# A change to a kernel

A Trainium2 kernel in raw Bass. Each change is traced through the code before it is run; then its result is given, and at the end why.

## The inputs

From the reference program:

~~~python
D_MODEL = 1024
BATCH = 1
SEQ = 256
DEPTH = 4
N_MIXERS = 3
HEAD_DIM = 64
RMS_EPS = 1e-6
NSA_HEADS = 16
NSA_GROUPS = 4
NSA_REP = NSA_HEADS // NSA_GROUPS
NSA_KV = NSA_GROUPS * HEAD_DIM
CMP_BLOCK = 32
CMP_STRIDE = 16
CMP_HIDDEN = 256
SLC_BLOCK = 64
SLC_TOPK = 16
WINDOW = 512
WIN_QBLOCK = 128
NSA_Q_CHUNK = 64
NSA_IN = NSA_HEADS * HEAD_DIM + 6 * NSA_KV + 3 * NSA_HEADS
NSA_SPLITS = [NSA_HEADS * HEAD_DIM + i * NSA_KV for i in range(7)]
MOBA_HEADS = 16
MOBA_BLOCK = 256
MOBA_TOPK = 3
MOBA_Q_CHUNK = 32
CONV_WIDTH = 3
D_FF = -(-8 * D_MODEL // (3 * 256)) * 256
DEPTH_2 = 2
MEM_LEN = 256
N_MIXERS_2 = 2
N_LAYERS_A = (DEPTH_2 + 1) // 2
N_LAYERS_B = DEPTH_2 // 2
MEM_HEADS = 4
MEM_HEAD_DIM = 128
MEM_W = MEM_HEADS * MEM_HEAD_DIM
CHUNK = 128
A_WIDTH = D_MODEL
A_GROUPS = 8
A_GROUP_DIM = A_WIDTH // A_GROUPS
MLA_HEADS = 8
Q_LORA = 512
KV_LORA = 256
NOPE_DIM = 128
ROPE_DIM = 64
V_DIM = 128
QK_DIM = NOPE_DIM + ROPE_DIM
ROPE_BASE = 10000.0
Q_BLOCK = 128
def setup_inputs(seed=0):
    out = dict(first_inputs(seed))
    for name, value in second_inputs(seed + 1).items():
        if name != "x":
            out[name + "_2"] = value
    return out
def setup_inputs(seed=0):
    import zlib
    import numpy as np
    out = dict(_drawn_inputs(seed))
    spreads = {}
    factors = {'mem_norm_g_2': 3.344,
     'mem_qn_g_2': 4.887,
     'mem_kn_g_2': 3.466,
     'a_ln_b_2': 2.711,
     'b_q_norm_g_2': 3.79,
     'b_qn_g_2': 3.256,
     'b_kn_g_2': 5.362,
     'moe_b_group_2': 3.065,
     'moe_b_expert_2': 3.12}
    for name, (base, spread) in spreads.items():
        noise = np.random.default_rng([zlib.crc32(name.encode()), seed]).standard_normal(out[name].shape)
        drawn = base * np.exp(spread * noise) if base else spread * noise
        out[name] = __import__('jax').numpy.asarray(drawn.astype(out[name].dtype))
    for name, factor in factors.items():
        out[name] = (out[name] * factor).astype(out[name].dtype)
    return out
~~~

## The kernel

This version passes the check below. Parts that the changes do not touch are left out, as marked.

~~~python
import math
from contextlib import ExitStack
import concourse.bass as bass
import numpy as np
from concourse import mybir
from concourse.alu_op_type import AluOpType as ALU
F32 = mybir.dt.float32
F32R = mybir.dt.float32r
BF16 = mybir.dt.bfloat16
I32 = mybir.dt.int32
ACT = mybir.ActivationFunctionType
AX = mybir.AxisListType.X
P = 128
T = 2
S = T * P
D = 1024
KD = D // P
PIECE = 2048
# ... lines 19 to 30 left out
MLA_H, NOPE, ROPE, VD = 8, 128, 64, 128
# ... lines 32 to 40 left out
class Tally:
    def __init__(self):
        self.piece = 0
        self.fill = 0
        self.at = 0
        self.readers = [[]] * 4
# ... lines 47 to 52 stand in the diff
        self.norm = 0
        self.heads = 0
        self.h = 0
        self.outputs = 0
        self.halves = False
# ... lines 58 to 61 left out
    def flip_reader(self, act_fill_read, dve_fill_read):
        self.turn += 1
        if self.turn % 2:
            self.act_f += 1
# ... lines 66 to 71 stand in the diff
        self.dve_z += 0 if gelu else 1
        self.chunk_free.append((self.act_z, self.dve_z))
def build(nc, a, out):
    ctx = ExitStack()
    with ctx:
# ... lines 77 to 90 left out
        xh = sb("xh", [P, 12, S], F32R)
        xl = sb("xl", [P, 12, S], F32R)
# ... lines 93 to 136 left out
        gT = sb("gT", [P, P])
# ... lines 138 to 141 left out
        gqr = sb("gqr", [P, ROPE])
        gkr = sb("gkr", [P, ROPE])
        mbias = sb("mbias", [P, 2, 36])
        wr = z[:, :, 2608:2608 + KD * 36].rearrange("p i (k n) -> p i k n", k=KD)
        wrhl = sb("wrhl", [P, 2, KD, 72], F32R)
        wrh, wrl = wrhl[:, :, :, 0:36], wrhl[:, :, :, 36:72]
# ... lines 148 to 219 left out
        cosb = sb("cosb", [P, T, ROPE // 2])
# ... lines 221 to 232 left out
        split_tail = sem("split_tail")
# ... lines 234 to 238 left out
        h_ready = sem("h_ready")
# ... lines 240 to 252 left out
        dve_step = sem("dve_step")
# ... lines 254 to 259 left out
        small_loaded = sem("small_loaded")
# ... lines 261 to 267 left out
        router_heads = sem("router_heads")
        router_split = sem("router_split")
        angles_ready = sem("angles_ready")
        sines_ready = sem("sines_ready")
# ... lines 272 to 342 left out
            return x[:, 0:8, :].rearrange("p a b -> p (a b)")
        def over(ap, shape, *at):
# ... lines 345 to 350 stand in the diff
                j = i // 3
                h_src = lambda t, k: h[:, t, k * P:(k + 1) * P]
# ... lines 353 to 357 left out
                if i % 3 == 0:
# ... lines 359 to 367 left out
                    e["gemm_in"](w_in, 0, KD, [(1536, 358)], zdst, at={2: lambda: e["nsa_gelu"](j)})
                    e["nsa_queries"](j)
# ... lines 370 to 376 stand in the diff
                    e["gemm_in"](a["moba_w_in"][0], 0, KD, [(2048, 512)], zdst)
                    e["moba_flips"](1)
                    e["moba"](a["moba_w_in"][0], (2560, 512), zdst)
                    e["prep"](lambda t, k: o_src(t, 6 + k), 2, None, "o", first=6)
                    e["gemm_out"](a["moba_w_out"][0], KD, begun=True)
                else:
# ... lines 383 to 386 left out
                    e["gemm_in"](a["conv_w_in"][0], 0, KD, [(512, 512)], zdst, between=lambda: e["conv"](0))
                    e["gemm_out"](a["conv_w_out"][0], KD, first=8, between=lambda: e["conv"](1))
                e["prep"](h_src, KD, G_FFN + 8 * i, "h")
                e["stats"](lambda t: h[:, t, :], D)
                e["glu"](11, lambda u, w, k0: a[("ffn_w_gate", "ffn_w_up")[w]][i, k0 * P:(k0 + 4) * P, bass.ds(u * FF, FF)]
# ... lines 392 to 398 stand in the diff
            e["stats"](lambda t: h[:, t, :], D)
            e["final_norm"]()
            e["gemm_in"](a["w_mem_kv_2"], 0, KD, [(0, 512)], lambda t, c, w: z[:, t, 1536 + c:1536 + c + w], back=2)
            e["gemm_in"](a["w_mem_kv_2"], 0, KD, [(512, 512)], lambda t, c, w: mv[:, t, c - 512:c - 512 + w], back=2,
                         between=lambda: e["norm_memory_keys"]())
            for i in range(2):
                e["prep"](h_src, KD, G_N1 + 8 * i, "h")
                e["stats"](lambda t: h[:, t, :], D)
                if i == 0:
# ... lines 408 to 410 left out
                    e["gemm_in"](a["a_w_in_2"][0], 0, KD, [(2048, 512)], zdst, between=lambda: e["gmlp_values"]())
                    e["gemm_in"](a["a_w_in_2"][0], 0, KD, [(0, 512)], zdst, gelu=True, between=lambda: e["gmlp_queries"]())
# ... lines 413 to 533 left out
        def flips_of_pairs(src, col, dst, n, first=0):
# ... lines 535 to 580 left out
        def plan_in(w, k0, K, chunks, dst, gelu=False, back=1, defer=False, between=None, pick=None, at={}):
# ... lines 582 to 592 left out
        nothing = lambda *x, **y: None
# ... lines 594 to 596 left out
        walk(plan | dict(gemm_in=plan_in, gemm_out=lambda w, K, **_: width_of.extend([PIECE] * (K // 2)),
                         glu=lambda units, *x, **_: width_of.extend([PIECE] * (3 * units)),
# ... lines 599 to 607 left out
        def _(sp):
            c = Tally()
            def load(n, dsts, srcs):
                wait(sp, tail_made, raw_last[n] + 1)
                for dst, src in zip(dsts, srcs):
                    sp.dma_start(dst, src).then_inc(piece_loaded[raw_slot[n]], 16)
            def gemm_in(w, k0, K, chunks, dst, gelu=False, back=1, defer=False, between=None, pick=None, at={}):
                kp = min(K, 4)
                m = kp // 2
                for c0, width in chunks:
                    for k in range(0, K, kp):
                        slot = raw_at(c.piece)[:, 0:kp * width].rearrange("p (k n) -> p k n", k=kp)
                        if pick:
                            slot = slot.rearrange("p k (n x) -> p k n x", x=P)
                            src = pick(w)[:, k:k + kp]
                        else:
                            src = w.rearrange("(k p) n -> p k n", p=P)[:, k:k + kp, c0:c0 + width]
                        load(c.piece, [slot[:, 0:m], slot[:, m:kp]], [src[:, 0:m], src[:, m:kp]])
                        c.piece += 1
            def gemm_out(w, K, first=0, between=None, begun=False):
                for k in range(0, K, 2):
                    slot = raw_at(c.piece).rearrange("p (k n) -> p k n", k=2)
                    load(c.piece, [slot[:, i, :] for i in range(2)],
# ... lines 631 to 637 stand in the diff
                        sp.dma_start(to[:, :, w, :], up(u, w, k0).rearrange("(k p) n -> p k n", p=P))\
                            .then_inc(piece_loaded[slot], 16)
                def down_piece(u, slot):
                    to = raw[:, slot, :].rearrange("p (k n) -> p k n", k=2)
                    for j in range(2):
                        sp.dma_start(to[:, j, :], down(u, j)).then_inc(piece_loaded[slot], 16)
                n = c.piece
                for i in range(2):
                    sp.wait_ge(tail_made, n + i - RING + 1)
                    gate_up_piece(0, 4 * i, (n + i) % RING)
                if loaded:
                    loaded()
                n += 2
                with sp.Fori(1, units) as u:
                    m = 3 * u + (n - 3)
                    sp.wait_ge(tail_made, m - RING + 1)
                    gate_up_piece(u, 0, n % RING)
                    sp.wait_ge(tail_made, m - RING + 2)
                    gate_up_piece(u, 4, (n + 1) % RING)
                    sp.wait_ge(tail_made, m - RING + 3)
                    down_piece(u - 1, (n + 2) % RING)
                n += 3 * (units - 1)
                sp.wait_ge(tail_made, n - RING + 1)
                down_piece(units - 1, n % RING)
                c.piece = n + 1
                c.h += 4
# ... lines 664 to 679 left out
            def late_setup():
                g = rows[:, 0, :]
                for at, src, n in ((G_FFN, a["norm_ffn"], 32), (G_N1, a["norm1_g_2"], 16),
                                   (G_N2, a["norm2_g_2"], 16), (G_CQ, a["b_q_norm_g_2"], 4),
                                   (G_CQ + 4, a["b_kv_norm_g_2"], 2)):
                    sp.dma_start(g[at:at + n, :], src.rearrange("l (k p) -> (l k) p", p=P)).then_inc(rows_loaded, 16)
                for at, src, n in ((G_MQ, a["mem_qn_g_2"], 2), (G_MK, a["mem_kn_g_2"], 2),
                                   (G_BQ, a["b_qn_g_2"][:, 0:NOPE], 1), (G_BK, a["b_kn_g_2"][:, 0:NOPE], 1),
                                   (G_BS, a["a_b_s_2"][0], 8)):
                    sp.dma_start(g[at:at + n, :], src).then_inc(rows_loaded, 16)
# ... lines 690 to 692 left out
                for at, src in ((R_POSK, a["nsa_cmp_pos_k"]), (R_POSV, a["nsa_cmp_pos_v"])):
                    sp.dma_start(g[at:at + 32, :], src.rearrange("l (j i) d -> (l j) (i d)", i=2)).then_inc(rows_loaded, 16)
            def final_norm():
                c.h += 2
            def load_memory():
# ... lines 698 to 701 left out
                for dst, src in ((final_gain, a["norm_final"].rearrange("(o n) -> o n", o=1)),
                                 (ln_gain, a["a_ln_g_2"]), (ln_bias, a["a_ln_b_2"])):
                    sp.dma_start(dst, src.broadcast_to([P, D])).then_inc(wide_loaded, 16)
# ... lines 705 to 733 left out
            wait(sp, h_ready, c.h)
# ... lines 735 to 737 left out
        def _(pe):
# ... lines 739 to 750 left out
            def four(blocks, m, free):
                for s, v in c.readers[c.at]:
                    pe.wait_ge(s, v)
                for q, b in enumerate(blocks):
                    ins = nc.tensor.transpose(bank[4 + c.at][0:m, q * P:(q + 1) * P], b, ident[:, :])
                ins.then_inc(fill_ready, 1)
                c.readers[c.at] = free
                c.fill += 1
                c.at = (c.at + 1) % 4
            def prep(src, K, gain, source, first=0):
# ... lines 761 to 766 left out
                    pe.wait_ge(dve_z_read, c.dve_z)
                elif source == "o":
# ... lines 769 to 780 stand in the diff
                nc.tensor.matmul(y, x0, cols(head), start=start, stop=False)
                nc.tensor.matmul(y, x0, cols(tail), start=False, stop=False)
# ... lines 783 to 788 left out
            def chunk_piece(k0, K, k, width, rows=range(4), at={}):
                kp = min(K, 4)
                pair = 2 * (c.chunk % 2)
                pe.wait_ge(tail_made, c.piece + 1)
                s = c.piece % RING
                for kk in rows[0:kp]:
# ... lines 795 to 802 stand in the diff
                                    xl[:, x, t * P:(t + 1) * P],
                                    lambda r: r[:, s, kk * width:(kk + 1) * width],
                                    k + kk == 0, k + kk == K - 1)
                if kk == kp - 1:
                    ins.then_inc(piece_used, 1)
                    c.piece += 1
            def gemm_in(w, k0, K, chunks, dst, gelu=False, back=1, defer=False, between=None, pick=None, at={}):
                for c0, width in chunks:
                    chunk_bank_free()
                    for k in range(0, K, min(K, 4)):
                        chunk_piece(k0, K, k, width, at=at)
                        if between and not k:
                            between()
                    c.chunk_read(gelu)
            def early_tiles(f, b, ready):
                for s, v in ready:
# ... lines 819 to 824 stand in the diff
                c.fill += 1
                c.split += 1
            def out_half(k, t):
                pe.wait_ge(split_tail, c.split_base + (3 if k == 0 else k // 2 + 1))
                pe.wait_ge(tail_made, c.piece + 1)
                s = c.piece % RING
                for kk in range(2):
                    for hf in range(2):
                        ins = three(bank[2 * t + hf][:, :], xh[:, k + kk, t * P:(t + 1) * P], xl[:, k + kk, t * P:(t + 1) * P],
                                    lambda r: r[:, s, kk * 1024 + hf * 512:kk * 1024 + hf * 512 + 512], k + kk == 0, False)
# ... lines 835 to 843 left out
            def gemm_out(w, K, first=0, between=None, begun=False):
# ... lines 845 to 848 left out
                for k in range(4 if begun else 0, K, 2):
                    pe.wait_ge(split_tail, c.split_base + k // 2 + 1)
# ... lines 851 to 857 left out
                    elif between and not k:
                        late = (c.chunk - 1) % 2
                        order = [(kk, t, hf) for t in (1 - late, late) for kk in range(2) for hf in range(2)]
                    for i, (kk, t, hf) in enumerate(order):
# ... lines 862 to 864 left out
                        x = (first + k + kk) % 12
                        ins = three(bank[2 * t + hf][:, :], xh[:, x, t * P:(t + 1) * P],
                                    xl[:, x, t * P:(t + 1) * P],
                                    lambda r: r[:, s, kk * 1024 + hf * 512:kk * 1024 + hf * 512 + 512],
                                    k + kk == 0, k + kk == K - 1)
                        if final and kk == 1 and i < 7:
                            ins.then_inc(output_ready, 1)
                    ins.then_inc(piece_used, 1)
                    c.piece += 1
                    if between and not k:
# ... lines 875 to 884 stand in the diff
                                        lambda r: r[:, slot, kk * 512:(kk + 1) * 512], k0 + kk == 0, k0 + kk == KD - 1)
                    ins.then_inc(piece_used, 1)
# ... lines 887 to 893 left out
                def down_piece(slot, first, final):
# ... lines 895 to 897 left out
                    for i, (j, t, hf) in enumerate(order):
# ... lines 899 to 906 left out
                                               stop=final and j == 1, skip_group_check=True)
                        if final and j == 1 and i < 7:
# ... lines 909 to 915 stand in the diff
                base = c.piece
                def unit(u, first):
# ... lines 918 to 1174 left out
            def moe(i):
                v0, c0 = c.unit, c.piece
                y0 = 8 * i
# ... lines 1178 to 1184 stand in the diff
                def scores():
                    pe.wait_ge(router_copied, i + 1)
# ... lines 1187 to 1353 left out
            walk(dict(setup=setup, late_setup=late_setup, last_setup=nothing, prep=prep, stats=stats, gemm_in=gemm_in, gemm_out=gemm_out, glu=glu,
                      load_memory=nothing, norm_memory_keys=norm_memory_keys, memory_keys=memory_keys, nsa_blocks=nsa_blocks,
# ... lines 1356 to 1362 left out
        def _(act):
            c = Tally()
            def make_head(n, width):
                act.wait_ge(piece_loaded[raw_slot[n]], 32 * raw_turn[n])
                wait(act, piece_used, n - RING + 1)
                nc.scalar.activation(head[:, n % RING, 0:width], raw_at(n)[:, 0:width], ACT.Copy).then_inc(head_made, 1)
# ... lines 1369 to 1380 left out
            def setup():
# ... lines 1382 to 1387 left out
                nc.scalar.activation(gT[:, 0:EARLY], bank[0][:, 0:EARLY], ACT.Copy).then_inc(gains_ready, 1)
                act.wait_ge(gains_ready, 1)
            def late_setup():
# ... lines 1391 to 1397 stand in the diff
                nc.scalar.activation(sinb[:, :, :], ang[:, 0, :, :], ACT.Sin)
                nc.scalar.activation(cosb[:, :, :], ang[:, 0, :, :], ACT.Sin, scale=0.5).then_inc(sines_ready, 1)
            def prep(src, K, gain, source, first=0):
                if not first:
# ... lines 1402 to 1417 stand in the diff
                    c.at = (c.at + 1) % 4
                    c.split += 1
# ... lines 1420 to 1422 left out
            def stats(src, width):
                wait(act, h_ready, c.h)
                for t in range(T):
                    n = T * c.norm + t
                    wait(act, squares, n - 1)
                    nc.scalar.activation(junk[:, t, 0:width], src(t), ACT.Square, accum_out=ss[:, n:n + 1]).then_inc(squares, 1)
                c.norm += 1
            def chunk_out(norm, chunk, dst, gelu):
# ... lines 1431 to 1434 left out
                for t in range(T if gelu else 1):
                    r = T * norm + t
                    y = dst(t, c0, width)
                    nc.scalar.activation(y, as_dst(bank[pair + t][:, 0:width], y), ACT.Gelu if gelu else ACT.Copy, scale=rstd[:, r:r + 1]).then_inc(act_z_read, 1)
# ... lines 1439 to 1454 left out
            def early_heads(f, b):
                def run():
                    act.wait_ge(fill_ready, c.fill + 1)
                    nc.scalar.activation(xh[:, 2 * f:2 * f + 2, :], bank[b][:, :].rearrange("p (k s) -> p k s", k=2), ACT.Copy)\
                        .then_inc(split_head, 1)
                    c.fill += 1
                    c.split += 1
                return run
            def gemm_out(w, K, first=0, between=None, begun=False):
                for k in range(2 if begun else 0, K, 2):
                    step()
                    if between and k == (2 if begun else 0):
                        between()
# ... lines 1468 to 1474 stand in the diff
                    for t in range(T):
                        nc.scalar.activation(sil[:, t, :], bank[first + t][:, 0:FF], ACT.Silu,
                                             scale=rstd[:, r + t:r + t + 1]).then_inc(silu_done, 1)
                def gated_heads(v):
                    for t in range(T):
                        act.wait_ge(gatedT, 2 * v + (t + 1))
                        nc.scalar.activation(ah[:, :, t * P:(t + 1) * P],
                                             bank[6 + t][:, 0:2 * P].rearrange("p (j s) -> p j s", j=2),
                                             ACT.Copy).then_inc(gated_head, 1)
                def head_of(u, m):
                    act.wait_ge(piece_loaded[m % RING], 32 * u + 32 * (m // RING + 1))
                    act.wait_ge(piece_used, 3 * u + (m - RING + 1))
# ... lines 1487 to 1492 stand in the diff
                base = c.piece
                def unit(u, more):
                    m = base - 3
                    head_of(u, m + 2)
                    gated_heads(u + (v0 - 1))
                    head_of(u, m + 3)
                    act.wait_ge(piece_used, 3 * u + (m + 2))
                    silu(u)
                    if more:
                        head_of(u, m + 4)
                with act.Fori(1, units - 1) as u:
                    unit(u, True)
                unit(units - 1, base + 3 * (units - 1) + 1 < len(width_of))
                c.piece = base + 3 * (units - 1)
                gated_heads(v0 + units - 1)
                step()
                c.unit += units
                c.h += 4
# ... lines 1511 to 1521 left out
            def attend(part, jobs, beside={}):
                units = units_of(jobs)
                for i in range(len(units) + 3):
# ... lines 1525 to 1539 left out
                    if 2 <= i < len(units) + 2:
# ... lines 1541 to 1543 left out
                        nc.scalar.activation(probsT_of(u)[:, 0:w], bank[4 + u % 2][:, 0:w], ACT.Copy).then_inc(probT_copied, 1)
# ... lines 1545 to 1560 left out
            def nsa_compress(j):
# ... lines 1562 to 1564 left out
                nc.scalar.activation(position_row, bank[7][HD:HD + 1, :], ACT.Copy).then_inc(position_copied, 1)
# ... lines 1566 to 1706 left out
            def moe(i):
# ... lines 1708 to 1720 left out
                def gated_heads(n):
# ... lines 1722 to 1725 left out
                    else:
                        b = spot(n, 0)
                        nc.scalar.activation(ah[:, :, b * P:(b + 1) * P],
                                             bank[6 + b][:, 0:2 * P].rearrange("p (j s) -> p j s", j=2),
                                             ACT.Copy).then_inc(gated_head, 1)
                def y_heads(s):
                    last = last_of(s)
                    act.wait_ge(piece_used, c0 + 3 * last + 5 if last < N_EXPERT - 1 else c0 + 3 * N_EXPERT)
                    for hf in range(2):
                        nc.scalar.activation(rows_of(row_h, xh, s)[:, hf * 512:(hf + 1) * 512],
                                             bank[2 * (s % 2) + hf][:, :], ACT.Copy).then_inc(y_head, 1)
                act.wait_ge(router_sums, i + 1)
                nc.scalar.activation(lgT[0:72, :], bank[0][0:72, 0:S], ACT.Copy).then_inc(router_copied, 1)
# ... lines 1739 to 1791 left out
            walk(dict(setup=setup, late_setup=late_setup, last_setup=last_setup, prep=prep, stats=stats, gemm_in=gemm_in, gemm_out=gemm_out, glu=glu,
                      load_memory=nothing, norm_memory_keys=norm_memory_keys, memory_keys=memory_keys, nsa_blocks=nsa_blocks,
# ... lines 1794 to 1800 left out
        def _(dve):
# ... lines 1802 to 1806 left out
            def link(ins):
                count(ins)
                dve.wait_ge(dve_step, steps[0])
            def make_tail(n, width):
                dve.wait_ge(head_made, n + 1)
                s = n % RING
                nc.vector.tensor_tensor(tail[:, s, 0:width], raw_at(n)[:, 0:width], head[:, s, 0:width].bitcast(F32),
                                        ALU.subtract).then_inc(tail_made, 1)
# ... lines 1815 to 1822 left out
                c.owed -= 1
            def setup():
# ... lines 1825 to 1834 stand in the diff
                link(nc.vector.scalar_tensor_tensor(qkg[:, 2:3], gT[:, G_BQ:G_BQ + 1], float(QK) ** -0.5,
                                                    gT[:, G_BK:G_BK + 1], ALU.mult, ALU.mult))
                link(nc.vector.tensor_scalar(gqr[:, :], gqr[:, :], float(QK) ** -0.5 * float(HD) ** 0.5, None, ALU.mult))
                dve.wait_ge(consts_made, 2)
                posf = r1[:, 0, :]
                link(nc.vector.tensor_copy(posf, posi[:, :]))
                for t in range(T):
                    link(nc.vector.tensor_scalar(ang[:, 0, t, :], freq[:, :], r1[:, 0, t:t + 1], None, ALU.mult))
                magic = 1.5 * 2.0 ** 23
                link(nc.vector.tensor_scalar(ang[:, 1, :, :], ang[:, 0, :, :], 1.0 / (2 * math.pi), magic, ALU.mult, ALU.add))
                link(nc.vector.tensor_scalar(ang[:, 1, :, :], ang[:, 1, :, :], magic, None, ALU.subtract))
                part1 = 6.28125
                part2 = math.floor((2 * math.pi - part1) * 2 ** 22) / 2 ** 22
                part3 = 2 * math.pi - part1 - part2
                for part in (part1, part2, part3):
                    link(nc.vector.scalar_tensor_tensor(ang[:, 0, :, :], ang[:, 1, :, :], -part, ang[:, 0, :, :],
# ... lines 1851 to 1873 stand in the diff
                    c.at = (c.at + 1) % 4
                    c.split += 1
# ... lines 1876 to 1878 left out
            def stats(src, width):
                n = T * c.norm
                dve.wait_ge(squares, n + T)
                nc.vector.tensor_scalar(var[:, n:n + T], ss[:, n:n + T], 1.0 / width, EPS, ALU.mult, ALU.add)\
# ... lines 1883 to 1910 left out
            def add_residual():
                for hf in range(2):
                    for t in range(T):
# ... lines 1914 to 1919 left out
                        nc.vector.tensor_tensor(x, x, bank[2 * t + hf][:, :], ALU.add).then_inc(h_ready, 1)
                c.h += 4
            def early_tails(f, b):
                def run():
                    dve.wait_ge(split_head, c.split + 1)
                    nc.vector.tensor_tensor(xl[:, 2 * f:2 * f + 2, :], bank[b][:, :].rearrange("p (k s) -> p k s", k=2),
                                            xh[:, 2 * f:2 * f + 2, :].bitcast(F32), ALU.subtract).then_inc(split_tail, 1)
                    c.fill += 1
                    c.split += 1
                return run
            def gemm_out(w, K, first=0, between=None, begun=False):
                for k in range(2 if begun else 0, K, 2):
                    step()
# ... lines 1933 to 1939 stand in the diff
                    for t in range(T):
                        k = rstd[:, r + t:r + t + 1]
                        dve.wait_ge(silu_done, 2 * u + (2 * v0 + t + 1))
                        nc.vector.scalar_tensor_tensor(actb[:, t, :], bank[first + t][:, FF:2 * FF], k, sil[:, t, :],
                                                       ALU.mult, ALU.mult).then_inc(gated, 1)
                def gated_tails(v):
                    for t in range(T):
                        dve.wait_ge(gated_head, 2 * v + (t + 1))
                        x = ah[:, :, t * P:(t + 1) * P].bitcast(F32)
                        nc.vector.tensor_tensor(al[:, :, t * P:(t + 1) * P],
                                                bank[6 + t][:, 0:2 * P].rearrange("p (j s) -> p j s", j=2), x,
                                                ALU.subtract).then_inc(gated_tail, 1)
                def tail_of(u, m):
                    dve.wait_ge(head_made, 3 * u + (m + 1))
                    s = m % RING
# ... lines 1955 to 1961 stand in the diff
                    m = base - 3
                    tail_of(u, m + 2)
                    gated_tails(u + (v0 - 1))
                    tail_of(u, m + 3)
                    gate_unit(u)
                    if more:
                        tail_of(u, m + 4)
                with dve.Fori(1, units - 1) as u:
                    unit(u, True)
                unit(units - 1, base + 3 * (units - 1) + 1 < len(width_of))
                c.piece = base + 3 * (units - 1)
                gated_tails(v0 + units - 1)
                step()
                c.unit += units
                add_residual()
# ... lines 1977 to 2081 left out
            def nsa(j, w, chunk, dst):
# ... lines 2083 to 2118 left out
                def output(m):
                    def run():
# ... lines 2121 to 2124 left out
                        nc.vector.tensor_tensor(x, x, bank[2 + m % 2][:, :], ALU.add).then_inc(cmp_out_copied, 1)
# ... lines 2126 to 2152 left out
            def conv_taps(half):
# ... lines 2154 to 2156 left out
                four = range(4 * half, 4 * half + 4)
# ... lines 2158 to 2166 left out
            def conv(half):
# ... lines 2168 to 2173 left out
                for f in range(2 * half, 2 * half + 2):
                    y = kT[:, 8 + 2 * f:10 + 2 * f, :]
                    x = (2 * f + 8) % 12
                    dve.wait_ge(split_head, c.split + 1)
                    nc.vector.tensor_tensor(xl[:, x:x + 2, :], y, xh[:, x:x + 2, :].bitcast(F32),
                                            ALU.subtract).then_inc(split_tail, 1)
                    c.split += 1
            def final_norm():
                dve.wait_ge(rstd_ready, c.norm)
                dve.wait_ge(wide_loaded, 48)
                for t in range(T):
                    n = T * (c.norm - 1) + t
                    nc.vector.scalar_tensor_tensor(h[:, t, :], h[:, t, :], rstd[:, n:n + 1], final_gain,
                                                   ALU.mult, ALU.mult).then_inc(h_ready, 1)
                c.h += 2
            def gmlp_norms():
# ... lines 2190 to 2196 left out
                nc.vector.tensor_scalar(lnr[:, :], mvar[:, :, 1], EPS, None, ALU.add).then_inc(ln_var, 1)
# ... lines 2198 to 2293 left out
            def moe(i):
# ... lines 2295 to 2303 left out
                def row_tail(t):
                    dve.wait_ge(row_heads, T * i + t + 1)
                    nc.vector.tensor_tensor(row_l[:, t, :, :], h[:, t, :].rearrange("q (p k) -> q k p", k=KD),
                                            row_h[:, t, :, :].bitcast(F32), ALU.subtract).then_inc(row_tails, 1)
# ... lines 2308 to 2415 left out
                def weigh_slots():
# ... lines 2417 to 2422 left out
                    nc.vector.tensor_tensor(cw[:, 1, :, :], cw[:, 1, :, :], cw[:, 0, :, :], ALU.subtract).then_inc(weights_ready, 1)
                def slot_tail(k):
                    dve.wait_ge(slot_heads, KD * i + k + 1)
                    nc.vector.scalar_tensor_tensor(slot_xl[:, k, :], bank[7][:, :], gN2[:, i, k:k + 1],
                                                   slot_xh[:, k, :].bitcast(F32), ALU.mult, ALU.subtract).then_inc(slot_tails, 1)
# ... lines 2428 to 2434 left out
                def gated_tails(n):
                    dve.wait_ge(gated_head, 2 * v0 + jobs_before(n + 1))
                    if n < WHOLE:
                        nc.vector.tensor_tensor(al[:, :, :], bank[6][:, :].rearrange("p (j s) -> p j s", j=2),
                                                ah[:, :, :].bitcast(F32), ALU.subtract).then_inc(gated_tail, 2)
                    else:
                        b = spot(n, 0)
                        x = ah[:, :, b * P:(b + 1) * P].bitcast(F32)
                        nc.vector.tensor_tensor(al[:, :, b * P:(b + 1) * P],
                                                bank[6 + b][:, 0:2 * P].rearrange("p (j s) -> p j s", j=2), x,
                                                ALU.subtract).then_inc(gated_tail, 1)
# ... lines 2446 to 2451 left out
                def y_tails(s):
                    for hf in range(2):
                        dve.wait_ge(y_head, 8 * i + 2 * s + hf + 1)
                        at = slice(hf * 512, (hf + 1) * 512)
                        nc.vector.tensor_tensor(rows_of(row_l, xl, s)[:, at], bank[2 * (s % 2) + hf][:, :],
                                                rows_of(row_h, xh, s)[:, at].bitcast(F32), ALU.subtract).then_inc(y_tail, 1)
# ... lines 2458 to 2506 left out
                for hf in range(2):
                    for t in range(T):
# ... lines 2509 to 2511 left out
                        nc.vector.tensor_tensor(x, x, acc(t, hf)[:, :], ALU.add).then_inc(h_ready, 1)
                c.h += 4
            walk(dict(setup=setup, late_setup=late_setup, last_setup=last_setup, prep=prep, stats=stats, gemm_in=gemm_in, gemm_out=gemm_out, glu=glu,
                      load_memory=nothing, norm_memory_keys=norm_memory_keys, memory_keys=memory_keys, nsa_blocks=nsa_blocks,
# ... lines 2516 to 2522 left out
        def _(pool):
            c = Tally()
            steps = [0]
            def link(ins):
                steps[0] += 1
                ins.then_inc(pool_step, 1)
                pool.wait_ge(pool_step, steps[0])
            def setup():
# ... lines 2531 to 2534 left out
                for i in range(2):
                    pool.dma_start(wr[:, i, :, 0:N_GROUP], a["moe_w_group_2"][i].rearrange("(k p) n -> p k n", p=P))\
                        .then_inc(small_loaded, 16)
                    pool.dma_start(wr[:, i, :, N_GROUP:36], a["moe_w_expert_2"][i].rearrange("(k p) n -> p k n", p=P))\
                        .then_inc(small_loaded, 16)
                    pool.dma_start(mbias[:, i, 0:N_GROUP], a["moe_b_group_2"][i:i + 1, :].broadcast_to([P, N_GROUP]))\
                        .then_inc(small_loaded, 16)
                    pool.dma_start(mbias[:, i, N_GROUP:36], a["moe_b_expert_2"][i:i + 1, :].broadcast_to([P, N_EXPERT]))\
                        .then_inc(small_loaded, 16)
                pool.dma_start(gN2[:, :, :], a["norm2_g_2"].rearrange("i (p k) -> p i k", k=KD)).then_inc(small_loaded, 16)
                pool.dma_start(gqr[:, :], a["b_qn_g_2"][0:1, NOPE:QK].broadcast_to([P, ROPE])).then_inc(small_loaded, 16)
                pool.dma_start(gkr[:, :], a["b_kn_g_2"][0:1, NOPE:QK].broadcast_to([P, ROPE])).then_inc(small_loaded, 16)
                for t in range(T):
                    pool.dma_start(posi[:, t:t + 1], a["positions_2"][0, t * P:(t + 1) * P].rearrange("(p o) -> p o", o=1))\
                        .then_inc(small_loaded, 16)
# ... lines 2550 to 2657 left out
            def moe(i):
                pool.wait_ge(h_ready, c.h)
# ... lines 2660 to 2686 left out
~~~

## The check

Each version is built for the chip and then run in the instruction-level simulator with its race detector on. The run must end, and the outputs must be finite and agree with the reference within bounds. A version can fail by a data race, a semaphore race, a deadlock, NaN or inf, wrong values, a read of memory that it has not written, or a refusal by the build. The simulator fills memory that was never written with NaN and refuses most reads of bytes that still belong to an earlier tile. The race detector takes semaphore waits and drains, with what follows from them, as order. Queue order serves between TensorE's matmuls and transposes, except in the row-tile case below; on another engine it does not order a compute instruction's write after an earlier compute instruction's read, whatever the distance. It also counts as data races, when nothing orders them, two engines on one PSUM bank and 32-partition quadrant, reads included; two matmuls from different row tiles of one tiling mode into one bank and quadrant; and two Pool instructions in which different Q7 cores both read or both write the same 16 partitions, the cores being counted from each operand's start partition. A wait on an engine's compute instruction covers its earlier compute instructions. Most reads of SBUF or PSUM bytes last written under another tensor's name are refused, padding included.

## Change 1, to the kernel above

~~~diff
--- before.py
+++ after.py
@@ -47,6 +47,7 @@
         self.split = 0
         self.out_base = 0
         self.split_base = 0
+        self.single = False
         self.turn = self.act_f = self.dve_f = 0
         self.chunk = self.act_z = self.dve_z = 0
         self.chunk_free = []
@@ -66,6 +67,8 @@
             return "act", [(act_fill_read, self.act_f)]
         self.dve_f += 1
         return "dve", [(dve_fill_read, self.dve_f)]
+    def splits(self, k):
+        return self.split_base + k // 2 + (2 if self.single and k else 1)
     def chunk_read(self, gelu):
         self.chunk += 1
         self.act_z += 2 if gelu else 1
@@ -345,6 +348,10 @@
             for k in at:
                 ap = ap.unsqueeze(k)
             return ap.broadcast_to(shape)
+        def fills_of(K, gain, first):
+            if K == KD and gain is not None and not first:
+                return (0, 1), (1, 1), (2, 2), (4, 2), (6, 2)
+            return tuple((k, 2) for k in range(0, K, 2))
         def walk(e):
             e["setup"]()
             for i in range(4):
@@ -370,7 +377,7 @@
                     e["gemm_in"](w_in, 0, KD, [(2252, 356)], zdst, at={2: lambda: e["nsa_hidden"](j), 4: lambda: e["nsa_keys_values"](j)})
                     e["nsa"](j, w_in, (1894, 358), zdst)
                     e["prep"](lambda t, k: o_src(t, 6 + k), 2, None, "o", first=6)
-                    e["gemm_out"](a["nsa_w_out"][j], KD, begun=True, between=e["last_setup"] if i == 0 else None)
+                    e["gemm_out"](a["nsa_w_out"][j], KD, begun=True)
                 elif i == 1:
                     e["gemm_in"](a["moba_w_in"][0], 0, KD, [(512 * c, 512) for c in range(4)], zdst)
                     e["moba_flips"](0)
@@ -392,7 +399,7 @@
                          if not isinstance(u, int) else
                          a[("ffn_w_gate", "ffn_w_up")[w]][i, k0 * P:(k0 + 4) * P, u * FF:(u + 1) * FF],
                          lambda u, j: a["ffn_w_down"][i].rearrange("(u j p) n -> u j p n", j=2, p=P)[u, j],
-                         **({"loaded": e["load_memory"]} if i == 3 else {}))
+                         **({"loaded": e["load_memory"]} if i == 3 else {"between": e["last_setup"]} if i == 0 else {}))
             mem_src = lambda t, k: mem[:, t, k * P:(k + 1) * P]
             e["prep"](mem_src, KD, G_MEM, "mem")
             e["stats"](lambda t: mem[:, t, :], D)
@@ -631,7 +638,7 @@
                          [w[(k + i) * P:(k + i + 1) * P, :] for i in range(2)])
                     c.piece += 1
                 c.h += 4
-            def glu(units, up, down, loaded=None):
+            def glu(units, up, down, loaded=None, between=nothing):
                 def gate_up_piece(u, k0, slot):
                     to = raw[:, slot, :].rearrange("p (k g n) -> p k g n", k=4, g=2)
                     for w in range(2):
@@ -769,12 +776,13 @@
                     pe.wait_ge(o_ready, c.job)
                 if not first:
                     c.split_base = c.split
+                    c.single = K == KD and gain is not None
                     c.at = 0
-                for f in range(K // 2):
+                for k0, n in fills_of(K, gain, first):
                     if source == "h":
-                        pe.wait_ge(h_ready, c.h - (2 if f < 2 and c.halves else 0))
+                        pe.wait_ge(h_ready, c.h - (2 if k0 < 4 and c.halves else 0))
                     c.split += 1
-                    four([src(t, k) for k in (2 * f, 2 * f + 1) for t in range(T)], P, [(split_tail, c.split)])
+                    four([src(t, k) for k in range(k0, k0 + n) for t in range(T)], P, [(split_tail, c.split)])
             def stats(src, width):
                 c.norm += 1
             def three(y, x0, x1, cols, start, stop):
@@ -795,8 +803,8 @@
                     if k + kk in at:
                         at[k + kk]()
                     x = k0 + k + kk
-                    if x % 2 == 0:
-                        pe.wait_ge(split_tail, c.split_base + x // 2 + 1)
+                    if x % 2 == 0 or c.single and x == 1:
+                        pe.wait_ge(split_tail, c.splits(x))
                     x = x % 12
                     for t in range(T):
                         ins = three(bank[pair + t][:, 0:width], xh[:, x, t * P:(t + 1) * P],
@@ -819,6 +827,7 @@
                     pe.wait_ge(s, v)
                 if f == 0:
                     c.split_base = c.split
+                    c.single = False
                 for q, (k, t) in enumerate([(k, t) for k in (2 * f, 2 * f + 1) for t in range(T)]):
                     ins = nc.tensor.transpose(bank[b][:, q * P:(q + 1) * P], o[:, t, k * P:(k + 1) * P], ident[:, :])
                 ins.then_inc(fill_ready, 1)
@@ -875,10 +884,12 @@
                         between()
                 c.h += 4
                 c.halves = True
-            def glu(units, up, down, loaded=None):
+            def glu(units, up, down, loaded=None, between=nothing):
                 v0 = c.unit
                 def gate_up_piece(k0, slot, first=4):
                     for kk in range(4):
+                        if first == 2 and (kk % 2 == 0 or k0 + kk == 1):
+                            pe.wait_ge(split_tail, c.splits(k0 + kk))
                         for t in range(T):
                             ins = three(bank[first + t][:, :], xh[:, k0 + kk, t * P:(t + 1) * P],
                                         xl[:, k0 + kk, t * P:(t + 1) * P],
@@ -909,7 +920,6 @@
                             ins.then_inc(output_ready, 1)
                     ins.then_inc(piece_used, 1)
                 for i in range(2):
-                    pe.wait_ge(split_tail, c.split_base + 2 * i + 2)
                     pe.wait_ge(tail_made, c.piece + 1)
                     gate_up_piece(4 * i, c.piece % RING, 2)
                     c.piece += 1
@@ -1178,7 +1188,7 @@
                 def logits():
                     pe.wait_ge(router_split, 1)
                     for k in range(KD):
-                        pe.wait_ge(split_tail, c.split_base + k // 2 + 1)
+                        pe.wait_ge(split_tail, c.splits(k))
                         nc.tensor.matmul(bank[0][0:72, 0:S], wrhl[:, i, k, :], xh[:, k, :], start=(k == 0), stop=False)
                         ins = nc.tensor.matmul(bank[0][0:72, 0:S], wrhl[:, i, k, :], xl[:, k, :], start=False, stop=(k == KD - 1))
                     ins.then_inc(router_sums, 1)
@@ -1391,7 +1401,7 @@
                 act.wait_ge(gains_banked, 2)
                 nc.scalar.activation(gT[:, EARLY:124], bank[7][:, EARLY:124], ACT.Copy)
                 nc.scalar.activation(rT[:, 0:88], bank[7][:, 128:216], ACT.Copy).then_inc(gains_ready, 1)
-            def last_setup():
+            def last_setup(n):
                 act.wait_ge(small_loaded, 16 * 13)
                 nc.scalar.activation(wrh, wr[:, :, :, :], ACT.Copy).then_inc(router_heads, 1)
                 act.wait_ge(angles_ready, 1)
@@ -1402,16 +1412,17 @@
                     c.at = 0
                 if first == 12:
                     act.wait_ge(piece_used, c.piece)
-                for f in range(first // 2 % 6, first // 2 % 6 + K // 2):
+                for k0, n in fills_of(K, gain, first):
                     b = bank[4 + c.at]
+                    x = (first + k0) % 12
                     act.wait_ge(fill_ready, c.fill + 1)
                     if gain is None:
-                        ins = nc.scalar.activation(xh[:, 2 * f:2 * f + 2, :], b[:, :].rearrange("p (k s) -> p k s", k=2),
+                        ins = nc.scalar.activation(xh[:, x:x + 2, :], b[:, :].rearrange("p (k s) -> p k s", k=2),
                                                    ACT.Copy)
                     else:
-                        for i in range(2):
-                            g = gain + (2 * f - first) % 12 + i
-                            ins = nc.scalar.activation(xh[:, 2 * f + i, :], b[:, i * S:(i + 1) * S], ACT.Copy,
+                        for i in range(n):
+                            g = gain + k0 + i
+                            ins = nc.scalar.activation(xh[:, x + i, :], b[:, i * S:(i + 1) * S], ACT.Copy,
                                                        scale=gT[:, g:g + 1])
                     ins.then_inc(split_head, 1)
                     c.fill += 1
@@ -1468,7 +1479,7 @@
                 c.h += 4
             def final_norm():
                 c.h += 2
-            def glu(units, up, down, loaded=None):
+            def glu(units, up, down, loaded=None, between=nothing):
                 v0 = c.unit
                 r = T * (c.norm - 1)
                 def silu(u, first=4):
@@ -1487,6 +1498,7 @@
                     nc.scalar.activation(head[:, m % RING, :], raw[:, m % RING, :], ACT.Copy).then_inc(head_made, 1)
                 step()
                 step()
+                between(1)
                 act.wait_ge(rstd_ready, c.norm)
                 act.wait_ge(piece_used, c.piece)
                 silu(0, 2)
@@ -1825,10 +1837,16 @@
                 dve.wait_ge(gains_ready, 1)
             def late_setup():
                 dve.wait_ge(gains_ready, 2)
-            def last_setup():
-                dve.wait_ge(router_heads, 1)
-                nc.vector.tensor_tensor(wrl, wr[:, :, :, :], wrh.bitcast(F32), ALU.subtract)\
-                    .then_inc(router_split, 1)
+            def last_setup(n):
+                if n:
+                    dve.wait_ge(sines_ready, 1)
+                    link(nc.vector.tensor_tensor(cosb[:, :, :], cosb[:, :, :], cosb[:, :, :], ALU.mult))
+                    link(nc.vector.tensor_scalar(cosb[:, :, :], cosb[:, :, :], -2.0, 1.0, ALU.mult, ALU.add))
+                    dve.wait_ge(router_heads, 1)
+                    nc.vector.tensor_tensor(wrl, wr[:, :, :, :], wrh.bitcast(F32), ALU.subtract)\
+                        .then_inc(router_split, 1)
+                    return
+                dve.wait_ge(small_loaded, 16 * 13)
                 for i in range(2):
                     link(nc.vector.scalar_tensor_tensor(qkg[:, i:i + 1], gT[:, G_MQ + i:G_MQ + i + 1], float(MEM_D) ** -0.5,
                                                         gT[:, G_MK + i:G_MK + i + 1], ALU.mult, ALU.mult))
@@ -1851,23 +1869,21 @@
                                                         ALU.mult, ALU.add))
                 nc.vector.tensor_scalar(ang[:, 0, :, :], ang[:, 0, :, :], 3.1415925, -3.1415925, ALU.min, ALU.max)\
                     .then_inc(angles_ready, 1)
-                dve.wait_ge(sines_ready, 1)
-                link(nc.vector.tensor_tensor(cosb[:, :, :], cosb[:, :, :], cosb[:, :, :], ALU.mult))
-                link(nc.vector.tensor_scalar(cosb[:, :, :], cosb[:, :, :], -2.0, 1.0, ALU.mult, ALU.add))
             def prep(src, K, gain, source, first=0):
                 if not first:
                     c.at = 0
-                for f in range(first // 2 % 6, first // 2 % 6 + K // 2):
+                for k0, n in fills_of(K, gain, first):
                     b = bank[4 + c.at]
+                    x = (first + k0) % 12
                     dve.wait_ge(split_head, c.split + 1)
                     if gain is None:
-                        ins = nc.vector.tensor_tensor(xl[:, 2 * f:2 * f + 2, :], b[:, :].rearrange("p (k s) -> p k s", k=2),
-                                                      xh[:, 2 * f:2 * f + 2, :].bitcast(F32), ALU.subtract)
+                        ins = nc.vector.tensor_tensor(xl[:, x:x + 2, :], b[:, :].rearrange("p (k s) -> p k s", k=2),
+                                                      xh[:, x:x + 2, :].bitcast(F32), ALU.subtract)
                     else:
-                        for i in range(2):
-                            g = gain + (2 * f - first) % 12 + i
-                            ins = nc.vector.scalar_tensor_tensor(xl[:, 2 * f + i, :], b[:, i * S:(i + 1) * S],
-                                                                 gT[:, g:g + 1], xh[:, 2 * f + i, :].bitcast(F32),
+                        for i in range(n):
+                            g = gain + k0 + i
+                            ins = nc.vector.scalar_tensor_tensor(xl[:, x + i, :], b[:, i * S:(i + 1) * S],
+                                                                 gT[:, g:g + 1], xh[:, x + i, :].bitcast(F32),
                                                                  ALU.mult, ALU.subtract)
                     ins.then_inc(split_tail, 1)
                     c.fill += 1
@@ -1933,7 +1949,7 @@
                     if between and k == (2 if begun else 0):
                         between()
                 add_residual()
-            def glu(units, up, down, loaded=None):
+            def glu(units, up, down, loaded=None, between=nothing):
                 v0 = c.unit
                 r = T * (c.norm - 1)
                 def gate_unit(u, first=4):
@@ -1955,7 +1971,9 @@
                     nc.vector.tensor_tensor(tail[:, s, :], raw[:, s, :], head[:, s, :].bitcast(F32), ALU.subtract)\
                         .then_inc(tail_made, 1)
                 step()
+                between(0)
                 step()
+                between(1)
                 gate_unit(0, 2)
                 base = c.piece
                 def unit(u, more):
~~~

### Trace

1. Hunks in order.
- `Tally` gains `single` and `splits(k)`.
- `fills_of` cuts a gained, `first=0`, K=8 prep into fills of 1, 1, 2, 2, 2 tiles; otherwise pairs.
- `walk` moves `last_setup` from layer 0's `gemm_out` to layer 0's `glu`.
- SP `glu` takes an unused `between`.
- PE `prep` loops over `fills_of` and sets `single`.
- `chunk_piece`, `glu` and `logits` wait through `splits`; `early_tiles` clears `single`.
- ACT and DVE `prep` use `x=(first+k0)%12` and `g=gain+k0+i`.
- ACT `last_setup(n)` is called after two steps. DVE's is split: `between(0)` builds the angles, `between(1)` makes cosine and `wrl`.

2. How many increments does each side see? For K=8 with a gain, PE issues five `four` calls with `c.split` rising base+1 to base+5. ACT does five passes with one `split_head` and `c.fill += 1` each. DVE does five with one `split_tail` each. The three condition on the same K, gain and first, so the tallies stay equal. The `.then_inc` hangs on the last of the `range(n)` instructions, covering the earlier one.

3. Does `splits` give the right number? k=0: base+1. k=1: 0+2 = base+2. k=2,3: base+3. k=4,5: base+4. k=6,7: base+5. These match fills (0),(1),(2,3),(4,5),(6,7). With `single` false it is the old `k//2+1`. For a later prep continuing at slots 8 and up, k=8 gives base+6, the first split after five, and k=12 gives base+8, after two more pairs. Consistent.

4. Are all tiles waited for? `chunk_piece` waits at even x and at x=1 when single. `logits` waits at every k. In `glu`, the removed `split_base + 2 * i + 2` is replaced inside `gate_up_piece` under `first == 2`, at kk even or k0+kk == 1: piece 0 waits +1, +2, +3; piece 1 waits +4, +5. Both prologue calls pass 2, so unit 0 is covered, and the last wait covers later units' reads of `xh` and `xl`.

5. Banks. The fills go to 4, 5, 6, 7, then bank 4 again. Could the fifth overwrite bank 4 while DVE reads fill 1? `four` first waits on `c.readers[0]`, which fill 1 set to `(split_tail, base+1)`. DVE's read follows `split_head`, so ACT's read is over as well. Safe. The next prep at `c.at = 0` finds `readers[0]` = base+5, also right. `gate_up_piece` with `first=4` in unit 1 writes banks 4 and 5, after PE's wait for base+5. Unit 0 writes banks 2 and 3, not a fill bank.

6. Now `c.at` ends at 1 instead of 0 on PE, ACT and DVE alike. Later `four` calls rotate from there, and `c.readers` follows the rotation. One danger is `prep(..., 2, None, "o", first=6)`, whose bank now shifts by one: could it be a bank an early tile still occupies? `out_half` with k=0 waits `split_base + 3`, so all three early tiles have been read by DVE, and the loop of `gemm_out` with `begun` starts at k=4. This prep also waits `o_ready` for `c.job`. The flips' ACT and DVE readers are left out; the printed preps advance `c.at` equally.

7. Slot and gain arithmetic. Old `f` started at `first//2 % 6`, so slot 2f equals `(first + k0) % 12` for first=6 (slot 6) and first=12 (slot 0). Old gain `(2f-first)%12`: for first=12, f=0 it is 0, which is k0. Same. `k0 < 4` for the half wait equals `f < 2`; `add_residual` goes hf outer, so 2 of 4 increments cover columns 0 to 511, tiles 0 to 3.

8. `gemm_out` still waits `split_base + k//2 + 1`. Does a single prep reach it? A prep of `o` passes gain None, so it is paired and clears `single`; the early path clears it too. The conv `gemm_out(first=8)` follows a single prep; whether `split_base` moves there stands in left-out lines 845 to 848, so it stays unjudged. The conv splits count one per pair in the printed DVE code.

9. The move of `last_setup`. `wr` is `z[:, :, 2608:2896]`. Layer 0's input chunks end at 2252+356 = 2608, so nothing printed overwrites it before `glu(0)`. Layer 1 writes up to 3072. Does that follow the reads? ACT's read precedes `router_heads`, on which DVE waits. DVE's read of `wr` precedes its `add_residual` increments of `h_ready`, for which ACT's `stats` waits (`wait(act, h_ready, c.h)`) before layer 1's chunk writes. For DVE's own later write, the chain runs through PE, which waits on `h_ready` for the next fills. Ordered.

10. Data of the moved block. DVE formerly got the small loads through `router_heads`; now `between(0)` waits `small_loaded, 16 * 13` before `gqr` and `posi`. The count printed: 8 + 1 + 1 + 1 + 2 = 13 DMAs, so the full total is awaited, which is what the Trainium skill's DMA page demands of a completion semaphore. `gT` columns past `EARLY` come with `gains_ready` 2, taken in `late_setup`. `consts_made` stays.

11. Deadlock? ACT: step, step, `small_loaded`, wrh, wait `angles_ready`, sines. DVE: step, `between(0)` to `angles_ready`, step (needs ACT's second head, issued before ACT blocks), then `sines_ready` and `router_heads`. `between(0)` needs nothing from ACT's block. ACT's second step may need `piece_used`, which rests on earlier tails; DVE's first step is not held by it. The graph is acyclic. PE itself waits on `router_split` only in the MoE's `logits`.

12. Races inside. `cosb` is read after `sines_ready`, which sits on the second Sin; both following DVE ops are linked through `dve_step`. `wrl` is read by PE behind `router_split`, which implies `router_heads`. `wrhl` halves are disjoint columns. `ang` is read by ACT after `angles_ready`; where `ang`, `r1` and `freq` lie is left out. `link` is called outside any `Fori`, since the glu prologue precedes it.

13. Calls. `between(1)` in ACT and `between(0)`, `between(1)` in DVE reach `last_setup(n)`; the default `nothing` takes any arguments. The plan's `glu` takes `**_`. PE's `last_setup=nothing` is printed. Pool's `glu` entry is left out. Operands keep their dtypes and memories; single-tile fills use 256 of a bank's 512 columns.

14. Weighing. No printed line breaks. The riskiest new access is the fifth fill into bank 4, closed by `c.readers[c.at]` in `four`; next is the late read of `wr`, closed by the 2608 limit. Residual risk lies in left-out users of `c.at`, `split_base` and `ang`. The forecast is that it will pass.

Verdict before the run: it passes the check (chance of passing: 82 in 100).

### Result

The version passed the check. It also gave the right result on a Trainium2 chip.

## Why change 1 passed

A near version failed with a data race:

~~~text
RaceCondition: Single-core race (core 0)
READ(gqr) without proper synchronization with prior op WRITE(gqr) that updates small_loaded to 160, but this READ only waited on small_loaded >= 0. The prior op is SDMA packets on SWDGE queue 0 (qPoolDynamic) engines 0,1,2,3,4,5,6,7,8,9,10,11,12,13,14,15 (#9 on engine 0).
Prior Instruction I-18869 :  PL DMACopy out=[dt.float32@gqr_set:[[64, 128], [1, 64]]] in=[dt.float32@in_b_qn_g_2_dram_set+128:[[0, 128], [1, 64]]] queue=qPoolDynamic mode=Copy oob_is_err=True cce_op=AluOpType.bypass single_packet=False ant_dge_precooked=False  update:S[small_loaded]+=16
[cut]
~~~

From that version to this one (the hunks that bear on the fault; 11 others are left out):

~~~diff
--- before.py
+++ after.py
@@ -1836,4 +1847,5 @@
                         .then_inc(router_split, 1)
                     return
+                dve.wait_ge(small_loaded, 16 * 13)
                 for i in range(2):
                     link(nc.vector.scalar_tensor_tensor(qkg[:, i:i + 1], gT[:, G_MQ + i:G_MQ + i + 1], float(MEM_D) ** -0.5,
~~~

The weakest place is the start of DVE's `last_setup(0)`. It scales `gqr` in place and later copies `posi`, both of which Pool fills by DMA.

In the kernel before the change, DVE's block opened with `dve.wait_ge(router_heads, 1)`. ACT raises that semaphore only after `act.wait_ge(small_loaded, 16 * 13)`, so the loads were ordered through ACT. The change moves the `router_heads` wait into the `n` branch, which runs later. `dve.wait_ge(small_loaded, 16 * 13)` now stands directly before the moved work.

The printed loads are 8 + 1 + 1 + 1 + 2 = 13, so the wait is for the full 208.

The near version has the same split of `last_setup` but lacks that line. Its message names the `gqr` load, the tenth, taking `small_loaded` to 160, and a read that waited only for 0. The reader is cut from the message. It is likely `nc.vector.tensor_scalar(gqr[:, :], gqr[:, :], ...)`.

The deciding rule is in the message, and the DMA skill page agrees: a DMA's data is ordered for a consumer by a wait for its full semaphore count.

The finer fills also hold. All three engines loop over `fills_of`, `splits` gives base+1 to base+5, and the fifth fill in bank 4 waits on `c.readers[c.at]`.

The trace in hindsight. Step 10 decided it: it saw that DVE formerly got the loads "through `router_heads`" and counted 13 DMAs against the new wait, which is the order the near version lacked. Steps 2 to 5 close the fill counts and bank 4. One reason in step 8 is false: the printed preps of `o` pass `first=6`, so they skip the `if not first` block that sets `c.single` and do not clear it; of the printed code on that path only `early_tiles` does. Step 14 ranked the fifth fill and `wr` as riskiest, while the near run broke at the loads of step 10. Steps 6, 8, 9, 11, 12 and 13 lean on left-out lines (flips, conv's `split_base`, chunk writes, `step`, where `ang` lies, Pool's `glu` entry). The pass settles the doubts on `split_base` and `ang` for the checker, and the chip run gave the right result.

To carry over. When a block of setup is split or moved so that a wait lands in a later part, check which loads that wait had covered through another engine, and that the earlier part is still ordered after their full DMA count, by a wait of its own or through another engine.
